# A change to a kernel

A Trainium2 kernel in raw Bass. Each change is traced through the code before it is run; then its result is given, and at the end why.

## The inputs

From the reference program:

~~~python
D_MODEL = 1024
BATCH = 1
SEQ = 256
DEPTH = 2
GRID_W = 64
CTX_LEN = 256
HEAD_DIM = 64
ROPE_BASE = 10000.0
EPS = 1e-6
NEG_INF = -1e30
ATTN_SCALE = HEAD_DIM ** -0.5
Q_BLOCK = 128
CHUNK = 128
A_GROUPS = 4
A_GROUP_DIM = 128
A_WIDTH = A_GROUPS * A_GROUP_DIM
B_HEADS = 4
B_QK_WIDTH = 2 * B_HEADS * HEAD_DIM
B_V_DIM = 2 * HEAD_DIM
B_V_WIDTH = B_HEADS * B_V_DIM
KV_START = 2 * A_WIDTH + B_QK_WIDTH
EVEN_IN = 2 * A_WIDTH + 2 * B_QK_WIDTH + B_V_WIDTH
EVEN_OUT = A_WIDTH + B_V_WIDTH
C_HEADS = 16
C_KV_HEADS = 4
C_GROUP = C_HEADS // C_KV_HEADS
WINDOW = 128
C_Q_WIDTH = C_HEADS * HEAD_DIM
C_KV_WIDTH = C_KV_HEADS * HEAD_DIM
C_IN = C_Q_WIDTH + 2 * C_KV_WIDTH
FFN_HIDDEN = ((8 * D_MODEL + 3 * 256 - 1) // (3 * 256)) * 256
N_EVEN = (DEPTH + 1) // 2
N_ODD = DEPTH // 2
CHUNK_2 = 64
SWA_HEADS = 8
SWA_KV_HEADS = 2
SWA_GROUP = SWA_HEADS // SWA_KV_HEADS
SWA_WINDOW = 128
SWA_WIN_CHUNKS = (SWA_WINDOW + CHUNK_2 - 1) // CHUNK_2
RWKV_HEADS = 4
RWKV_W_RANK = 64
def setup_inputs(seed=0):
    out = dict(first_inputs(seed))
    for name, value in second_inputs(seed + 1).items():
        if name != "x":
            out[name + "_2"] = value
    return out
def setup_inputs(seed=0):
    import zlib
    import numpy as np
    out = dict(_drawn_inputs(seed))
    spreads = {}
    factors = {'norm1_g': 4.962,
     'norm2_g': 4.889,
     'sgu_b': 2.839,
     'diff_lq1': 8.0,
     'diff_lk1': 2.965,
     'diff_lq2': 2.913,
     'diff_subln_g': 6.918,
     'odd_sink': 8.0,
     'swa_sinks_2': 8.0,
     'rwkv_w_up_2': 4.546,
     'rwkv_a0_2': 8.0,
     'rwkv_k_k_2': 6.424,
     'rwkv_k_a_2': 4.824,
     'rwkv_gn_g_2': 5.117,
     'rwkv_gn_b_2': 8.0,
     'gate_bias_2': 4.828,
     'router_b_2': 5.618}
    for name, (base, spread) in spreads.items():
        noise = np.random.default_rng([zlib.crc32(name.encode()), seed]).standard_normal(out[name].shape)
        drawn = base * np.exp(spread * noise) if base else spread * noise
        out[name] = __import__('jax').numpy.asarray(drawn.astype(out[name].dtype))
    for name, factor in factors.items():
        out[name] = (out[name] * factor).astype(out[name].dtype)
    return out
~~~

## The kernel

This version passes the check below. Parts that the changes do not touch are left out, as marked.

~~~python
from contextlib import ExitStack
import numpy as np
import concourse.bass as bass
from concourse import mybir
F32 = mybir.dt.float32
F32R = mybir.dt.float32r
U32 = mybir.dt.uint32
ALU = mybir.AluOpType
ACT = mybir.ActivationFunctionType
AX_X = mybir.AxisListType.X
P = 128
D = 1024
KD = D // P
T = 256
TC = 256
TT = T + TC
# ... lines 17 to 21 left out
CHUNK = 4
RING = 11
SPLIT = 6
AHEAD = 4
# ... lines 26 to 48 left out
def offsets(cols):
    at, out = 0, {}
    for name, width in cols:
        out[name] = (at, at + width)
        at += width
# ... lines 54 to 59 stand in the diff
        a, b = CO[name]
        c[:value.shape[0], a:b] = value.reshape(value.shape[0], -1)
# ... lines 62 to 66 left out
    half = j % 32 < 16
# ... lines 68 to 90 left out
    low = (i // 2 == j // 2) & (i > j)
# ... lines 92 to 100 left out
FILL_INDEX = (2, 3)
FILL_START, FILL_LOW, FILL_NORM, FILL_MATRIX, FILL_LEVEL = 2, 2, 2, 3, 1
# ... lines 103 to 109 stand in the diff
    def tiles(name, idx, cols, k=KD, row=0, width=P):
        for c in cols:
# ... lines 112 to 114 left out
        for kk in range(KD):
# ... lines 116 to 118 left out
        for kk in range(k0, k0 + n):
            for c in range(CHUNK):
                blocks.append(("ada_w", (layer,), kk * P, (CHUNK * group + c) * P, P))
    def ffn(w_up, w_gate_col, w_val, w_val_idx, w_val_col, w_down, idx, didx, row, ada=None):
        pad()
        starts.append(len(blocks) // CHUNK)
        for f in range(FH):
            tiles(w_up, idx, [w_gate_col + f * P])
            tiles(w_val, w_val_idx, [w_val_col + f * P])
            if ada is not None:
                for h in ADA_HALVES[f]:
                    ada_rows(1, 6 * ada + h // 2, h % 2 * (KD // 2), KD // 2)
        for j in range(KD):
# ... lines 132 to 137 stand in the diff
    for g in range(4, 12):
        ada_rows(0, g, 0, KD)
# ... lines 140 to 145 stand in the diff
    for half in range(2):
# ... lines 147 to 152 stand in the diff
            blocks.append((w, (l,), kk * P, (C_DSA + 256, C_DSA + 640), 64))
        tiles(w, (l,), [C_FOX + 768], width=4)
        tiles(w, (l,), [C_SWA + 640])
        for kk in range(KD):
# ... lines 157 to 167 left out
        else:
            for e in range(EXPERTS):
# ... lines 170 to 176 stand in the diff
        def sb(name, *shape, dt=F32):
            return ctx.enter_context(nc.sbuf_tensor(name, [P, *shape], dt))
        def sem(name):
            return ctx.enter_context(nc.semaphore(name))
        ring = sb("ring", RING, CHUNK * P)
        WH, WL = sb("WH", SPLIT, CHUNK * P, dt=F32R), sb("WL", SPLIT, CHUNK * P, dt=F32R)
        X = sb("X", KD, TT)
        par = sb("par", NPAR)
        con = sb("con", NCON)
        smalls = sb("smalls", 160)
        mod = sb("mod", 2, 48, 2)
        modg = sb("modg", 4, KD, 2)
        idx8 = sb("idx8", 2, 8, dt=U32)
        csH, csL = sb("csH", 2 * KD, dt=F32R), sb("csL", 2 * KD, dt=F32R)
        with ExitStack() as feed_forward:
            def ffb(name, *shape, dt=F32):
                return feed_forward.enter_context(nc.sbuf_tensor(name, [P, *shape], dt))
            AH, AL = ffb("AH", KD, TT, dt=F32R), ffb("AL", KD, TT, dt=F32R)
            HH, HL = ffb("HH", FH, TT, dt=F32R), ffb("HL", FH, TT, dt=F32R)
# ... lines 196 to 201 stand in the diff
        NORM, ADA = bank[6], bank[7]
        ROWS = bank[6]
        MEAN = bank[7]
        def pr(name, a=0, b=None):
            lo, hi = PO[name]
            return par[:, lo + a:(hi if b is None else lo + b)]
        def cn(name, a=0, b=None):
            lo, hi = CO[name]
# ... lines 210 to 224 left out
        SQM = view(18432 - 4096, KD, TT)
# ... lines 226 to 232 left out
        SM = view(AT, 2, 512)
# ... lines 234 to 239 left out
        Q0, K0, U0, VG, VV = (view(2048 * n, 4, TT) for n in range(5))
        CAT0 = view(10240, KD, TT)
        VT = view(14336, 4, TT)
# ... lines 243 to 247 left out
        Q1, K1, KD1, V1 = view(0, KD, T), view(2048, 2, TT), view(3072, 4, TT), view(5120, 4, T)
        CAT1 = view(10240, KD, T)
        SQ_, SK, SKD = view(0, 4, T), view(1024, 1, T), view(1280, 2, T)
        FQ, FK, DQ, DQI = view(1792, 2, T), view(2304, 2, T), view(2816, 2, T), view(3328, 2, T)
        DKI, DKD, DKID, FC = view(3840, 1, T), view(4096, 1, T), view(4352, 1, T), view(4608, 4, T)
        SV, FV, DV = view(5632, 2, P), view(5888, 2, T), view(6400, 2, 68)
        RP = view(6656, KD, T)
        DSC, DWK, DMK, DT = view(8704, T), view(8960, T), view(9216, 2, T), view(9728, T)
# ... lines 256 to 277 left out
        IDXF, CWT = small(130, 4), view(W0, 2, 8)
# ... lines 279 to 285 stand in the diff
        a_hi = sem("a_hi")
        act_tmp, cw_done = sem("act_tmp"), sem("cw_done")
        silu_c = sem("silu_c")
        ada_row, ada_copied = sem("ada_row"), sem("ada_copied")
        ada_done, mod_ready = sem("ada_done"), sem("mod_ready")
        n_sq, n_mm, n_root, n_x, n_a = sem("norm_sq"), sem("norm_mm"), sem("norm_root"), sem("norm_x"), sem("norm_a")
        n_mean, n_c = sem("norm_mean"), sem("norm_centred")
        dve_chain, act_chain = sem("dve_chain"), sem("act_chain")
# ... lines 294 to 297 left out
        ready = sem("ready")
# ... lines 299 to 307 left out
        def unit(q, k, nk, mask, sink, vals, dst, last=True, bias=None):
# ... lines 309 to 364 left out
        def head_cols(m):
            h = 2 * (m % 2) + m // 4
            return slice(h * 64, (h + 1) * 64)
# ... lines 368 to 380 stand in the diff
            sp.wait_ge(n_a, 8 * 9)
            sp.dma_start(out, X[:, :, 0:T]).then_inc(out_done, 16)
# ... lines 383 to 389 stand in the diff
                slot, c = (n // CHUNK) % RING, n % CHUNK
                if c == 0:
                    pe.wait_ge(w_loaded[slot], 16 * (n // CHUNK // RING + 1))
                    st["free"] = st["free"] or signal
                return ring[:, slot, c * P:(c + 1) * P]
            def mm(o, l, r, start, stop, end=False, sig=True):
                ins = pe.matmul(o, l, r, start=start, stop=stop)
                if end:
                    ins.then_inc(gemm_done, 1)
                elif st["free"] and sig:
                    ins.then_inc(w_taken, 1)
                    st["free"] = False
                return ins
            def unit_begin():
                u = st["u"]
                if u >= BANKS:
                    pe.wait_ge(gemm_free, val(u - BANKS + 1, UNITS_FFN))
                st["u"] += 1
                return bank[u % BANKS]
            def tile(rhs, k, tt, m=P):
                b = unit_begin()
                for kk in range(k):
# ... lines 412 to 425 stand in the diff
                    pe.matmul(o, wh, lo(kk), start=False, stop=False)
                    ins = pe.matmul(o, wl, hi(kk), start=False, stop=kk == k - 1)
# ... lines 428 to 443 stand in the diff
                for kk in range(k0, k0 + n):
# ... lines 445 to 447 left out
                    if kk < KD - 1:
                        ins.then_inc(w_taken, 1)
# ... lines 450 to 484 left out
            def norm(ni, tt, layer_norm=False):
                SQ = SQN(ni)
                if layer_norm:
                    pe.wait_ge(gemm_free, st["u"])
                    for j in range(KD):
                        ins = pe.matmul(MEAN[:, 0:tt], cn("mean_d"), X[:, j, 0:tt], start=j == 0, stop=j == KD - 1)
                    ins.then_inc(n_mean, 1)
                for j in range(KD):
                    pe.wait_ge(n_sq, KD * ni + j + 1)
                    ins = pe.matmul(NORM[:, 0:tt], cn("mean_d"), SQ[:, j, 0:tt], start=j == 0, stop=j == KD - 1)
                ins.then_inc(n_mm, 1)
# ... lines 496 to 536 left out
            def ready_wait():
                st["ready"] += 1
                pe.wait_ge(ready, st["ready"])
            def pairs(n):
                for i, j in PAIRS[st["p"]:st["p"] + n]:
                    tile(lambda kk: X[:, kk, 0:T], KD, T)
                    tile(lambda kk: CAT2[:, sum(BR_K[:i]) + kk, :], BR_K[i], T)
# ... lines 544 to 551 stand in the diff
                                ada_turn(ROWF)
                            split_rows(h % 2 * (KD // 2), KD // 2)
                for j in range(KD):
                    b = unit_begin()
                    if j == 0:
                        pe.wait_ge(h_lo, val(st["h"] + FH, FH))
                    split_tile(b[:, 0:tt], lambda kk: HH[:, kk, 0:tt], lambda kk: HL[:, kk, 0:tt], FH)
                    if ada is not None and j == 0:
                        ada_turn(ROWF, done=ada == 1)
            def ffn(count, tt):
                skip_to_chunk()
                n0, u0, s0 = st["n"], st["u"], st["s"]
# ... lines 564 to 567 left out
                st["i"] = None
# ... lines 569 to 584 stand in the diff
                pe.wait_ge(gemm_free, u_q + j + 1)
# ... lines 586 to 599 left out
            SQ = SQM
# ... lines 601 to 603 left out
            ready_wait()
# ... lines 605 to 622 stand in the diff
                dup_unit(cn("rot"), t, T)
            ready_wait()
            for kv in range(4):
                dup_unit(cn(f"dup{kv % 2}"), K1[:, kv // 2, :], TT)
            ready_wait()
            attention(units_odd())
            ready_wait()
            for j in range(KD):
# ... lines 631 to 646 stand in the diff
                dup_unit(cn("dup0"), DKI[:, 0, :], T)
                dup_unit(cn("dup1"), DKI[:, 0, :], T)
                ready_wait()
# ... lines 650 to 768 left out
                if l == 1:
# ... lines 770 to 774 left out
                    ready_wait()
# ... lines 776 to 778 left out
                    ins.then_inc(gemm_done, 1)
                    ready_wait()
                    for e in range(EXPERTS):
# ... lines 782 to 791 stand in the diff
            SQ = SQM
            def f(o, i, fn, **kw):
                return nc.scalar.activation(o, i, fn, **kw)
            def copy_rows(row):
# ... lines 796 to 802 stand in the diff
                        act.wait_ge(n_c, KD * (ni - 5) + j + 1)
# ... lines 804 to 809 stand in the diff
                    act.wait_ge(n_x, KD * ni + j + 1)
# ... lines 811 to 818 stand in the diff
                            ins = f(d, d, ACT.Identity, scale=scale(j, s), bias=shift(j, s))
                    ins.then_inc(n_a, 1)
# ... lines 821 to 850 left out
            def gates(l, n):
                for i, j in PAIRS[st["p"]:st["p"] + n]:
# ... lines 853 to 856 left out
                    f(GATE[:, st["p"] % 2, :], bank[c % BANKS][:, 0:T], ACT.Sigmoid,
                      bias=pr(f"gate_b_{l}", i * KD + j, i * KD + j + 1)).then_inc(act_tmp, 1)
# ... lines 859 to 862 left out
            def high_parts(c0, upto):
                while st["c"] < upto:
                    c, s = c0 + st["c"], st["s"] + st["c"]
                    act.wait_ge(w_loaded[c % RING], val(16 * (c // RING + 1), 16 * PART_CHUNKS // RING))
                    if s >= SPLIT:
# ... lines 868 to 876 stand in the diff
                    if ada and q and ADA_HALVES[q - 1][-1] % 2:
                        copy_rows(ROWF)
                    act.wait_ge(gemm_done, val(u + 1, UNITS_FFN))
                    if st["h"] + q >= 2:
                        act.wait_ge(h_lo, val(st["h"] + q - 1, FH))
                    f(TMP[:, q % 2, 0:tt], bank[u % BANKS][:, 0:tt], ACT.Silu).then_inc(act_tmp, 1)
                    high_parts(c0, gate_chunks(q, ada) + 2 + AHEAD)
                    act.wait_ge(gemm_free, val(u + 2, UNITS_FFN))
                    f(HH[:, q, 0:tt], TMP[:, q % 2, 0:tt], ACT.Copy).then_inc(h_hi, 1)
                if ada:
                    high_parts(c0, gate_chunks(FH, ada) - 2 + AHEAD)
                    copy_rows(ROWF)
                high_parts(c0, part_chunks(ada))
            def ffn(k, count, tt, ada=False):
# ... lines 891 to 897 stand in the diff
                        st["tmp"] += FH
# ... lines 899 to 903 left out
                st["u"] = u0 + count * UNITS_FFN
# ... lines 905 to 923 stand in the diff
            f(lam[:, 2:4], lam[:, 0:2], ACT.Exp).then_inc(lam_exp, 1)
            st["u"] = 20
            attention(units_even(), rows=True)
            for h in range(4):
                act.wait_ge(at_out, 8 + 2 * (h + 1))
                f(SQ[:, h, :], CAT0[:, 4 + h, :], ACT.Square).then_inc(diff_sq, 1)
# ... lines 930 to 951 stand in the diff
                act.wait_ge(fox_e, l + 1)
                f(FC[0:4, 3, :], FC[0:4, 3, :], ACT.Ln, bias=1.0).then_inc(fox_ln, 1)
# ... lines 954 to 989 left out
                for j in range(KD):
                    act.wait_ge(n_a, KD * (5 + 2 * l) + j + 1)
                    f(AH[:, j, 0:T], X[:, j, 0:T], ACT.Copy).then_inc(a_hi, 1)
                if l == 1:
                    act.wait_ge(top_v, 1)
                    f(EE[:, 0:2], EE[:, 0:2], ACT.Exp).then_inc(top_e, 1)
# ... lines 996 to 1002 stand in the diff
            st = dict(u=0, a=0, g=0, tmp=0, chain=0, s=0, h=0, p=0, i=None)
            SQ = SQM
            def link(ins):
                st["chain"] += 1
                ins.then_inc(dve_chain, 1)
                dve.wait_ge(dve_chain, st["chain"])
            def take():
                dve.wait_ge(gemm_done, st["u"] + 1)
                st["u"] += 1
                return bank[(st["u"] - 1) % BANKS]
            def free(ins):
                ins.then_inc(gemm_free, 1)
# ... lines 1015 to 1019 left out
            def mark(semaphore):
                n, slot = marks.get(semaphore.name, (0, len(marks)))
                if n:
                    dve.wait_ge(semaphore, n)
                marks[semaphore.name] = (n + 1, slot)
                V.memset(small(140 + slot, 1), 0.0).then_inc(semaphore, 1)
            def go():
                mark(ready)
# ... lines 1028 to 1036 stand in the diff
                        V.tensor_tensor(src[:, j, 0:tt], src[:, j, 0:tt], MEAN[:, 0:tt], ALU.subtract).then_inc(n_c, 1)
                dve.wait_ge(n_root, ni + 1)
                link(V.reciprocal(RS[:, 0:tt], RS[:, 0:tt]))
# ... lines 1040 to 1058 stand in the diff
                link(V.tensor_tensor(RT1[:, 0, :], b, cn("sin"), ALU.mult))
                link(V.tensor_tensor(RT1[:, 1, :], q, cn("cos"), ALU.mult))
# ... lines 1061 to 1101 left out
                        V.tensor_copy(u["dst"], bank[4 + g % 2][b0:b0 + m, 0:P]).then_inc(at_out, 1)
# ... lines 1103 to 1122 left out
            def low_parts(c0, upto):
                while st["c"] < upto:
                    c, s = c0 + st["c"], st["s"] + st["c"]
                    dve.wait_ge(w_hi, val(s + 1, PART_CHUNKS))
                    V.tensor_tensor(WL[:, s % SPLIT, :], ring[:, c % RING, :], WH[:, s % SPLIT, :].bitcast(F32),
                                    ALU.subtract).then_inc(w_taken, 1)
                    st["c"] += 1
# ... lines 1130 to 1138 stand in the diff
                    dve.wait_ge(gemm_done, val(u + 1, UNITS_FFN))
                    dve.wait_ge(act_tmp, val(st["tmp"] + q + 1, FH))
                    if experts:
                        V.tensor_tensor(TMP[:, q % 2, 0:T], TMP[:, q % 2, 0:T], CW[:, st["i"], :], ALU.mult).then_inc(cw_done, 1)
# ... lines 1143 to 1149 left out
                for j in range(KD):
                    u = u0 + 2 * FH + j
                    low_parts(c0, min(part_chunks(ada), gate_chunks(FH, ada) - 2 + -(-FH * (j + 1) // CHUNK) + AHEAD))
                    dve.wait_ge(gemm_done, val(u + 1, UNITS_FFN))
                    dve.wait_ge(gemm_free, val(u - UNITS_FFN + 1, UNITS_FFN))
                    residual(j, bank[u % BANKS], tt, gate)
            def ffn(k, count, tt, gate, ada=False, experts=False):
                c0, u0 = FFN_START[k], st["u"]
# ... lines 1158 to 1164 stand in the diff
                        st["tmp"] += FH
# ... lines 1166 to 1183 left out
            def modulation(l, lo, hi):
                n = 2 * (hi - lo)
                src = ADA[:, 2 * lo:2 * hi].rearrange("p (j s) -> p j s", s=2)
                bias = pr(f"ada_b{l}", lo, hi).unsqueeze(2).broadcast_to([P, hi - lo, 2])
# ... lines 1188 to 1192 left out
            dve.wait_ge(a_hi, 1)
            link(V.tensor_tensor(csL[:, :], cs, csH[:, :].bitcast(F32), ALU.subtract))
# ... lines 1195 to 1203 stand in the diff
            settled()
            dve.wait_ge(gelu_v, 4)
# ... lines 1206 to 1246 left out
            link(V.scalar_tensor_tensor(CAT0[:, 4:8, :], CAT0[:, 4:8, :], lam[:, 6:7], SQ[:, 4:8, :], ALU.mult, ALU.mult))
            go()
# ... lines 1249 to 1263 stand in the diff
                rope(Q1[:, j, :] if j < 8 else K1[:, j - 8, 0:T], j)
# ... lines 1265 to 1270 left out
            go()
# ... lines 1272 to 1287 stand in the diff
                link(V.tensor_scalar(FC[0:4, 0, :], FC[0:4, 1, :], -1.0, None, ALU.mult))
                V.tensor_tensor(FC[0:4, 2, :], FC[0:4, 0, :], FC[0:4, 1, :], ALU.min).then_inc(fox_pre, 1)
# ... lines 1290 to 1313 left out
                    link(V.tensor_tensor(DSC, DSC, cn("chunks", qt * T, (qt + 1) * T), ALU.add))
# ... lines 1315 to 1471 left out
                if l == 1:
# ... lines 1473 to 1495 left out
                    go()
# ... lines 1497 to 1505 stand in the diff
                go()
                assert st["u"] == UB[l]["ffn"], (st["u"], UB)
                if l == 1:
# ... lines 1509 to 1517 stand in the diff
    out = {}
# ... lines 1519 to 1533 left out
def part_chunks(ada):
# ... lines 1535 to 1546 stand in the diff
        if blk is None:
# ... lines 1548 to 1550 left out
        dst = stream[n // CHUNK, :, (n % CHUNK) * P:(n % CHUNK + 1) * P]
        if isinstance(col, tuple):
            ws = width if isinstance(width, tuple) else (width,) * len(col)
            at = 0
# ... lines 1555 to 1559 left out
    par = np.zeros((P, NPAR), np.float32)
    def put(name, v):
        lo, hi = PO[name]
        par[:, lo:hi] = v
# ... lines 1564 to 1591 left out
        lo, hi = PO[f"fbias_{l}"]
# ... lines 1593 to 1595 left out
    xin = np.concatenate([a["x"][0], a["ctx"][0]], 0).T.reshape(KD, P, TT).transpose(1, 0, 2)
# ... lines 1597 to 1604 left out
~~~

## The check

Each version is built for the chip and then run in the instruction-level simulator with its race detector on. The run must end, and the outputs must be finite and agree with the reference within bounds. A version can fail by a data race, a semaphore race, a deadlock, NaN or inf, wrong values, a read of memory that it has not written, or a refusal by the build. The simulator fills memory that was never written with NaN and refuses most reads of bytes that still belong to an earlier tile.

## Change 1, to the kernel above

~~~diff
--- before.py
+++ after.py
@@ -54,6 +54,7 @@
     return out, at
 PO, NPAR = offsets(PARAM_COLS)
 CO, NCON = offsets(CONST_COLS)
+FIRST_PAR, FIRST_CON = PO["final_g"][0], CO["mean_e"][0]
 def constants():
     c = np.zeros((P, NCON), np.float32)
     def put(name, value):
@@ -103,7 +104,7 @@
 FILLED = sum(FILL_INDEX) + FILL_START + FILL_LOW + FILL_NORM + FILL_MATRIX + 10 * FILL_LEVEL
 assert FILLED == 3 * KD
 def stream_plan():
-    blocks, starts = [], []
+    blocks, starts, projections = [], [], []
     def pad():
         while len(blocks) % CHUNK:
             blocks.append(None)
@@ -132,6 +133,7 @@
             tiles(w_down, didx, [j * P], FH, row)
     for g in range(4):
         ada_rows(0, g, 0, KD)
+    projections.append(len(blocks) // CHUNK)
     tiles("even_w_in", (0,), [j * P for j in (*range(4), *range(8, 16))])
     wide("even_w_in", (0,), 512, 4)
     wide("even_w_in", (0,), 2048, 4)
@@ -140,6 +142,7 @@
     tiles("even_w_out", (0,), [j * P for j in range(KD)])
     for half in range(2):
         ffn("ffn_w_in", half * FH * P, "ffn_w_in", (0,), HID + half * FH * P, "ffn_w_out", (0,), (0,), half * FH * P, half)
+    projections.append(len(blocks) // CHUNK)
     tiles("odd_w_qkv", (0,), [j * P for j in range(10)])
     wide("odd_w_qkv", (0,), 1280, 2)
     tiles("odd_w_out", (0,), [j * P for j in range(KD)])
@@ -147,6 +150,7 @@
         ffn("ffn_w_in", half * FH * P, "ffn_w_in", (1,), HID + half * FH * P, "ffn_w_out", (1,), (1,), half * FH * P)
     for l in range(2):
         w = "w_in_2"
+        projections.append(len(blocks) // CHUNK)
         tiles(w, (l,), [C_SWA + j * P for j in range(5)] + [C_RWKV + j * P for j in range(8)]
               + [C_FOX + j * P for j in range(4)] + [C_DSA, C_DSA + P, C_DSA + 384, C_DSA + 512])
         for kk in range(KD):
@@ -170,7 +174,7 @@
                 ffn("exp_w1_2", 0, "exp_w3_2", (0, e), 0, "exp_w2_2", (0, e), (0, e), 0)
     while len(blocks) % (CHUNK * RING):
         blocks.append(None)
-    return blocks, starts
+    return blocks, starts, projections
 def build(nc, stream, params, consts, xin, out):
     rounds = stream.shape[0] // RING
     with ExitStack() as ctx:
@@ -196,6 +200,10 @@
             SQF, RSF = ffb("SQF", KD, TT), ffb("RSF", TT)
             TMP = ffb("TMP", 2, TT)
             ROWF = ffb("ROWF", CHUNK * P)
+        with ExitStack() as projecting:
+            PH = projecting.enter_context(nc.sbuf_tensor("PH", [P, KD, TT], F32R))
+            projecting.enter_context(nc.sbuf_tensor("gap", [P, 10240], F32))
+            PL = projecting.enter_context(nc.sbuf_tensor("PL", [P, KD, TT], F32R))
         A = sb("A", KD, TT)
         S = sb("S", SCR)
         bank = [ctx.enter_context(nc.psum_tensor(f"bank{i}", [P, 512], F32)) for i in range(8)]
@@ -279,7 +287,8 @@
         CWR, OH = view(W0 + 64, T), view(W0 + 320, 2, 8)
         w_loaded = [sem(f"w_loaded{i}") for i in range(RING)]
         w_taken = sem("w_taken")
-        inputs_in = sem("inputs_in")
+        cond_in, first_in, x_in, tables_in = sem("cond_in"), sem("first_in"), sem("x_in"), sem("tables_in")
+        a_lo = sem("a_lo")
         gemm_done, gemm_free = sem("gemm_done"), sem("gemm_free")
         w_hi, split_begun = sem("w_hi"), sem("split_begun")
         h_hi, h_lo = sem("h_hi"), sem("h_lo")
@@ -368,13 +377,20 @@
         block = ctx.enter_context(nc.Block())
         @block.sync
         def _(sp):
-            sp.dma_start(par[:, :], params).then_inc(inputs_in, 16)
+            first_par, first_con = slice(0, FIRST_PAR), slice(0, FIRST_CON)
+            sp.dma_start(par[:, first_par], params[:, first_par]).then_inc(cond_in, 16)
             for s in range(RING):
                 sp.dma_start(ring[:, s, :], stream[s]).then_inc(w_loaded[s], 16)
                 if s == 0:
-                    sp.dma_start(X[:, :, :], xin).then_inc(inputs_in, 16)
-                    sp.dma_start(con[:, :], consts).then_inc(inputs_in, 16)
-            with sp.Fori(1, rounds) as r:
+                    sp.dma_start(con[:, first_con], consts[:, first_con]).then_inc(first_in, 16)
+                if s == 7:
+                    sp.dma_start(X[:, :, :], xin).then_inc(x_in, 16)
+            for n in range(RING, 3 * RING):
+                sp.wait_ge(w_taken, n - RING + 2)
+                sp.dma_start(ring[:, n % RING, :], stream[n]).then_inc(w_loaded[n % RING], 16)
+            sp.dma_start(par[:, FIRST_PAR:], params[:, FIRST_PAR:]).then_inc(tables_in, 16)
+            sp.dma_start(con[:, FIRST_CON:], consts[:, FIRST_CON:]).then_inc(tables_in, 16)
+            with sp.Fori(3, rounds) as r:
                 for s in range(RING):
                     sp.wait_ge(w_taken, r * RING + (s - RING + 2))
                     sp.dma_start(ring[:, s, :], stream[r * RING + s]).then_inc(w_loaded[s], 16)
@@ -383,7 +399,7 @@
             sp.wait_ge(out_done, 16)
         @block.tensor
         def _(pe):
-            st = dict(n=0, u=0, a=0, g=0, s=0, h=0, ada=0, p=0, free=False, i=None, ready=0)
+            st = dict(n=0, u=0, a=0, g=0, s=0, h=0, ada=0, p=0, alo=0, free=False, i=None, ready=0)
             def val(x, per):
                 return x if st["i"] is None else st["i"] * per + x
             def weight(n, signal=True):
@@ -412,14 +428,16 @@
                     w = weight(st["n"])
                     mm(b[0:m, 0:tt], w[:, 0:m], rhs(kk), kk == 0, kk == k - 1, kk == k - 1)
                     st["n"] += 1
-            def split_tile(o, hi, lo, k):
+            def split_tile(o, hi, lo, k, fresh=False):
                 for kk in range(k):
+                    if fresh:
+                        pe.wait_ge(a_lo, st["alo"] + kk + 1)
                     n, s = st["n"], st["s"]
                     c = slice(n % CHUNK * P, (n % CHUNK + 1) * P)
                     first = n % CHUNK == 0
                     if first:
                         pe.wait_ge(w_taken, val(n // CHUNK + 1, PART_CHUNKS))
-                    wh, wl = WH[:, s % SPLIT, c], WL[:, s % SPLIT, c]
+                    wh, wl = (W[:, s % SPLIT, c][:, 0:o.shape[0]] for W in (WH, WL))
                     ins = pe.matmul(o, wh, hi(kk), start=kk == 0, stop=False)
                     if first:
                         ins.then_inc(split_begun, 1)
@@ -428,16 +446,29 @@
                     st["n"] += 1
                     st["s"] += n % CHUNK == CHUNK - 1
                 ins.then_inc(gemm_done, 1)
-            def tok_tiles(src, tiles, n):
-                n0 = st["n"]
-                for t in range(tiles):
-                    b = unit_begin()
-                    for kk in range(KD):
-                        w = weight(n0 + kk * n, signal=t == tiles - 1)
-                        slot, c = ((n0 + kk * n) // CHUNK) % RING, (n0 + kk * n) % CHUNK
-                        w = ring[:, slot, c * P:(c + n) * P]
-                        mm(b[:, 0:n * P], src(kk, t), w, kk == 0, kk == KD - 1, kk == KD - 1)
-                st["n"] = n0 + KD * n
+            def projection(tt, m=P, fresh=False):
+                split_tile(unit_begin()[0:m, 0:tt], lambda kk: PH[:, kk, 0:tt], lambda kk: PL[:, kk, 0:tt], KD, fresh)
+                if fresh:
+                    st["alo"] += KD
+            def split_tok_tiles(tiles, n):
+                units = [unit_begin()[:, 0:n * P] for _ in range(tiles)]
+                for kk in range(KD):
+                    at, s = st["n"] % CHUNK * P, st["s"]
+                    first = at == 0
+                    if first:
+                        pe.wait_ge(w_taken, st["n"] // CHUNK + 1)
+                    wh, wl = (W[:, s % SPLIT, at:at + n * P] for W in (WH, WL))
+                    for t, o in enumerate(units):
+                        tok = slice(t * P, (t + 1) * P)
+                        ins = pe.matmul(o, PH[:, kk, tok], wh, start=kk == 0, stop=False)
+                        if first and t == 0:
+                            ins.then_inc(split_begun, 1)
+                        pe.matmul(o, PL[:, kk, tok], wh, start=False, stop=False)
+                        ins = pe.matmul(o, PH[:, kk, tok], wl, start=False, stop=kk == KD - 1)
+                        if kk == KD - 1:
+                            ins.then_inc(gemm_done, 1)
+                    st["n"] += n
+                    st["s"] += st["n"] % CHUNK == 0
             def skip_to_chunk():
                 st["n"] += -st["n"] % CHUNK
             def ada_rows(k0, n):
@@ -544,8 +575,9 @@
                 st["p"] += n
             def ffn_part(tt, u0, ada=None):
                 for f in range(FH):
-                    for _ in range(2):
-                        split_tile(unit_begin()[:, 0:tt], lambda kk: AH[:, kk, 0:tt], lambda kk: AL[:, kk, 0:tt], KD)
+                    for half in range(2):
+                        split_tile(unit_begin()[:, 0:tt], lambda kk: AH[:, kk, 0:tt], lambda kk: AL[:, kk, 0:tt], KD,
+                                   fresh=ada == 0 and f == half == 0)
                     if ada is not None:
                         for h in ADA_HALVES[f]:
                             if h and h % 2 == 0:
@@ -569,16 +601,16 @@
                 st["n"], st["u"], st["s"] = n0 + count * PART_CHUNKS * CHUNK, u0 + count * UNITS_FFN, s0 + count * PART_CHUNKS
                 st["h"] += count * FH
             pe.wait_ge(silu_c, 1)
+            pe.wait_ge(first_in, 16)
             for g in range(4):
                 ada_rows(0, KD)
                 ada_turn(ROWM, done=g == 3)
             norm(0, TT)
             for j in range(12):
-                if j == 0:
-                    pe.wait_ge(n_a, 8)
-                tile(lambda kk: A[:, kk, :], KD, TT)
-            tok_tiles(lambda kk, t: A[:, kk, t * P:(t + 1) * P], 4, 4)
-            tok_tiles(lambda kk, t: A[:, kk, t * P:(t + 1) * P], 4, 4)
+                projection(TT, fresh=j == 0)
+            split_tok_tiles(4, 4)
+            split_tok_tiles(4, 4)
+            pe.wait_ge(tables_in, 32)
             u_q = 4
             for j in range(8):
                 t = (Q0 if j < 4 else K0)[:, j % 4, 0:T]
@@ -605,18 +637,17 @@
             for j in range(KD):
                 tile(lambda kk: CAT0[:, kk, :], KD, TT)
             norm(1, TT)
-            ready_wait()
             skip_to_chunk()
             for part in range(2):
                 ffn_part(TT, st["u"], ada=part)
                 st["h"] += FH
+                if part == 0:
+                    st["alo"] += KD
             norm(2, TT)
-            pe.wait_ge(n_a, 24)
             u_q = st["u"]
             for j in range(10):
-                tt = T if j < 8 else TT
-                tile(lambda kk: A[:, kk, 0:tt], KD, tt)
-            tok_tiles(lambda kk, t: A[:, kk, t * P:(t + 1) * P], 4, 2)
+                projection(T if j < 8 else TT, fresh=j == 0)
+            split_tok_tiles(4, 2)
             for j in range(10):
                 t = Q1[:, j, :] if j < 8 else K1[:, j - 8, 0:T]
                 pe.wait_ge(gemm_free, u_q + j + 1)
@@ -631,16 +662,16 @@
                 tile(lambda kk: CAT1[:, kk, :], KD, T)
             norm(3, T)
             ready_wait()
+            st["alo"] += KD
             ffn(2, T)
             norm(4, T)
-            pe.wait_ge(n_a, 40)
             for l in range(2):
                 for j in range(22):
-                    tile(lambda kk: X[:, kk, 0:T], KD, T)
-                tile(lambda kk: X[:, kk, 0:T], KD, T, m=4)
-                tok_tiles(lambda kk, t: X[:, kk, t * P:(t + 1) * P], 2, 1)
-                tok_tiles(lambda kk, t: X[:, kk, t * P:(t + 1) * P], 2, 1)
-                tok_tiles(lambda kk, t: X[:, kk, t * P:(t + 1) * P], 2, 2)
+                    projection(T, fresh=j == 0)
+                projection(T, m=4)
+                split_tok_tiles(2, 1)
+                split_tok_tiles(2, 1)
+                split_tok_tiles(2, 2)
                 ready_wait()
                 dup_unit(cn("dup0"), SK[:, 0, :], T)
                 dup_unit(cn("dup1"), SK[:, 0, :], T)
@@ -782,10 +813,9 @@
                         dup_unit(sel8[0:8, e, :], CWR[0:8, :], T)
                     ready_wait()
                 ready_wait()
+                st["alo"] += KD
                 ffn(2 if l == 0 else EXPERTS, T)
                 norm(6 + 2 * l, T, layer_norm=True)
-                if l == 0:
-                    pe.wait_ge(n_a, 8 * 7)
         @block.scalar
         def _(act):
             st = dict(u=0, a=0, g=0, tmp=0, s=0, h=0, ada=0, p=0, used=[0, 0], i=None)
@@ -796,7 +826,7 @@
                 act.wait_ge(ada_row, st["ada"] + 1)
                 f(row[0:2, :], ROWS[0:2, :], ACT.Copy).then_inc(ada_copied, 1)
                 st["ada"] += 1
-            def norm(ni, tt, src, dst, scale, shift, eps, split=False, rows=0):
+            def norm(ni, tt, src, dst, scale, shift, eps, split=False, rows=0, ahead=None):
                 SQ, RS = SQN(ni), RSN(ni)
                 for j in range(KD):
                     if ni >= 5:
@@ -804,6 +834,9 @@
                     f(SQ[:, j, 0:tt], src[:, j, 0:tt], ACT.Square).then_inc(n_sq, 1)
                 for _ in range(rows):
                     copy_rows(ROWM)
+                if ahead is not None:
+                    st["c"] = 0
+                    high_parts(ahead, AHEAD)
                 act.wait_ge(n_mm, ni + 1)
                 f(RS[:, 0:tt], NORM[:, 0:tt], ACT.Sqrt, bias=eps).then_inc(n_root, 1)
                 for j in range(KD):
@@ -811,8 +844,8 @@
                     for s in range(tt // T):
                         d = dst[:, j, s * T:(s + 1) * T]
                         if split:
-                            ins = f(AH[:, j, s * T:(s + 1) * T], SQ[:, j, s * T:(s + 1) * T], ACT.Identity,
-                                    scale=scale(j, s), bias=shift(j, s))
+                            ins = f(split[:, j, s * T:(s + 1) * T], SQ[:, j, s * T:(s + 1) * T], ACT.Identity,
+                                    bias=shift(j, s))
                         elif shift is None:
                             ins = f(d, d, ACT.Copy, scale=scale(j, s))
                         else:
@@ -868,9 +901,10 @@
                         act.wait_ge(split_begun, val(s - SPLIT + 2, PART_CHUNKS))
                     f(WH[:, s % SPLIT, :], ring[:, c % RING, :], ACT.Copy).then_inc(w_hi, 1)
                     st["c"] += 1
-            def ffn_part(c0, tt, ada):
+            def ffn_part(c0, tt, ada, kept=False):
                 u0 = st["u"]
-                st["c"] = 0
+                if not kept:
+                    st["c"] = 0
                 for q in range(FH):
                     u = u0 + 2 * q
                     high_parts(c0, gate_chunks(q, ada) + AHEAD)
@@ -891,7 +925,7 @@
                 c0, u0 = FFN_START[k], st["u"]
                 if ada:
                     for part in range(count):
-                        ffn_part(FFN_START[k + part], tt, True)
+                        ffn_part(FFN_START[k + part], tt, True, kept=part == 0)
                         st["u"] += UNITS_FFN
                         st["s"] += part_chunks(True)
                         st["h"] += FH
@@ -905,19 +939,24 @@
                 st["s"] += count * PART_CHUNKS
                 st["h"] += count * FH
                 st["tmp"] += count * FH
-            act.wait_ge(inputs_in, 48)
+            act.wait_ge(cond_in, 16)
             f(cs, pr("cvec"), ACT.Silu).then_inc(silu_c, 1)
             act.wait_ge(silu_c, 1)
             f(csH[:, :], cs, ACT.Copy).then_inc(a_hi, 1)
             norm_mod = lambda l, n: (lambda j, s: modg[:, 2 * l + n, j, s:s + 1])
             norm_sh = lambda l, n: (lambda j, s: mod[:, l, 24 * n + j, s:s + 1])
-            norm(0, TT, X, A, norm_mod(0, 0), norm_sh(0, 0), pr("eps6"), rows=4)
+            act.wait_ge(x_in, 16)
+            norm(0, TT, X, A, None, norm_sh(0, 0), pr("eps6"), split=PH, rows=4, ahead=PROJ_START[0])
+            high_parts(PROJ_START[0], 16)
             for j in range(4):
                 act.wait_ge(gemm_free, j + 1)
                 f(U0[:, j, :], U0[:, j, :], ACT.Gelu)
+            high_parts(PROJ_START[0], 36)
             for t in range(4):
                 act.wait_ge(gemm_free, 12 + t + 1)
                 f(VT[:, t, :], VT[:, t, :], ACT.Gelu).then_inc(gelu_v, 1)
+            high_parts(PROJ_START[0], 40)
+            st["s"] += 40
             act.wait_ge(v_var, 1)
             f(VRS, VRS, ACT.Sqrt, bias=pr("eps6")).then_inc(v_root, 1)
             act.wait_ge(lam_sum, 1)
@@ -930,22 +969,29 @@
             act.wait_ge(diff_var, 1)
             f(SQ[:, 4:8, :], SQ[:, 4:8, :], ACT.Sqrt, bias=pr("eps6")).then_inc(diff_root, 1)
             act.wait_ge(gemm_free, 20 + 8 + 4 + 4 + 8)
-            norm(1, TT, X, A, norm_mod(0, 1), norm_sh(0, 1), pr("eps6"), split=True)
+            norm(1, TT, X, A, None, norm_sh(0, 1), pr("eps6"), split=AH, ahead=FFN_START[0])
             st["u"] = 44
             ffn(0, 2, TT, ada=True)
             act.wait_ge(gemm_free, st["u"])
             act.wait_ge(mod_ready, 1)
-            norm(2, TT, X, A, norm_mod(1, 0), norm_sh(1, 0), pr("eps6"))
+            norm(2, TT, X, A, None, norm_sh(1, 0), pr("eps6"), split=PH, ahead=PROJ_START[1])
+            high_parts(PROJ_START[1], 24)
+            st["s"] += 24
             st["u"] += 10 + 4 + 10 + 4
             SINK = lambda h: pr("odd_sink", h, h + 1)
             attention(units_odd())
             st["u"] += KD
             act.wait_ge(gemm_free, st["u"])
-            norm(3, T, X, A, norm_mod(1, 1), norm_sh(1, 1), pr("eps6"), split=True)
+            norm(3, T, X, A, None, norm_sh(1, 1), pr("eps6"), split=AH)
             ffn(2, 2, T)
             act.wait_ge(gemm_free, st["u"])
-            norm(4, T, X, X, lambda j, s: pr("final_g", j, j + 1), None, pr("eps6"))
+            norm(4, T, X, X, lambda j, s: pr("final_g", j, j + 1), None, pr("eps6"), ahead=PROJ_START[2])
             for l in range(2):
+                for j in range(KD):
+                    act.wait_ge(n_a, KD * (4 + 2 * l) + j + 1)
+                    f(PH[:, j, 0:T], X[:, j, 0:T], ACT.Copy).then_inc(a_hi, 1)
+                high_parts(PROJ_START[2 + l], 54)
+                st["s"] += 54
                 SINK = lambda h: pr(f"sinks_{l}", h, h + 1)
                 act.wait_ge(fox_pre, l + 1)
                 f(FC[0:4, 3, :], FC[0:4, 2, :], ACT.Exp).then_inc(fox_e, 1)
@@ -996,7 +1042,7 @@
                 st["u"] = UB[l]["ffn"]
                 ffn(4 + 2 * l, 2 if l == 0 else EXPERTS, T)
                 norm(6 + 2 * l, T, X, X, lambda j, s: pr(f"ln2g_{l}", j, j + 1),
-                     lambda j, s: pr(f"ln2b_{l}", j, j + 1), pr("eps5"))
+                     lambda j, s: pr(f"ln2b_{l}", j, j + 1), pr("eps5"), ahead=PROJ_START[3] if l == 0 else None)
         @block.vector
         def _(dve):
             V = nc.vector
@@ -1028,9 +1074,11 @@
             def copy_units(dsts, m=P):
                 for d in dsts:
                     free(V.tensor_copy(d, take()[0:d.shape[0], 0:d.shape[1]]))
-            def norm(ni, tt, src, dst, split=None):
+            def norm(ni, tt, src, dst, split=None, ahead=None):
                 SQ, RS = SQN(ni), RSN(ni)
-                dst = SQ if split else dst
+                if ahead is not None:
+                    st["c"] = 0
+                    low_parts(ahead, AHEAD)
                 if ni >= 5:
                     dve.wait_ge(n_mean, ni - 4)
                     for j in range(KD):
@@ -1040,19 +1088,39 @@
                 if ni >= 5:
                     dve.wait_ge(n_c, KD * (ni - 4))
                 for j in range(KD):
-                    V.tensor_tensor(dst[:, j, 0:tt], src[:, j, 0:tt], RS[:, 0:tt], ALU.mult).then_inc(n_x, 1)
+                    if split:
+                        for s in range(tt // T):
+                            cols = slice(s * T, (s + 1) * T)
+                            ins = V.scalar_tensor_tensor(SQ[:, j, cols], src[:, j, cols], split[0](j, s), RS[:, cols],
+                                                         ALU.mult, ALU.mult)
+                    else:
+                        ins = V.tensor_tensor(dst[:, j, 0:tt], src[:, j, 0:tt], RS[:, 0:tt], ALU.mult)
+                    ins.then_inc(n_x, 1)
                 if split:
-                    scale, shift = split
-                    dve.wait_ge(n_x, KD * (ni + 1))
+                    gain, shift, high, low = split
                     for j in range(KD):
+                        dve.wait_ge(n_a, KD * ni + j + 1)
                         for s in range(tt // T):
-                            ins = V.tensor_scalar(TMP[:, j % 2, s * T:(s + 1) * T], SQ[:, j, s * T:(s + 1) * T],
-                                                  scale(j, s), shift(j, s), ALU.mult, ALU.add)
-                        link(ins)
-                        dve.wait_ge(n_a, KD * ni + j + 1)
-                        ins = V.tensor_tensor(AL[:, j, 0:tt], TMP[:, j % 2, 0:tt], AH[:, j, 0:tt].bitcast(F32), ALU.subtract)
-                        link(ins)
-                    go()
+                            cols = slice(s * T, (s + 1) * T)
+                            ins = V.scalar_tensor_tensor(low[:, j, cols], SQ[:, j, cols], shift(j, s),
+                                                         high[:, j, cols].bitcast(F32), ALU.add, ALU.subtract)
+                        ins.then_inc(a_lo, 1)
+            def projections(k, outs):
+                c0, end, total = PROJ_START[k], 0, sum(x[1] for x in outs)
+                for d, chunks, put in outs:
+                    end += chunks
+                    low_parts(c0, int(min(total, -(-end // 1) + AHEAD)))
+                    b = take()[0:d.shape[0], 0:d.shape[1]]
+                    free(V.tensor_copy(d, b) if put is None else put(d, b))
+                st["s"] += int(total)
+            def input_low(low, n0):
+                high = PH if low is PL else AH
+                for j in range(KD):
+                    dve.wait_ge(a_hi, n0 + j + 1)
+                    V.tensor_tensor(low[:, j, 0:T], X[:, j, 0:T], high[:, j, 0:T].bitcast(F32),
+                                    ALU.subtract).then_inc(a_lo, 1)
+            def tok(dsts, chunks):
+                return [(d, chunks if i == 0 else 0, None) for i, d in enumerate(dsts)]
             def rope(q, j):
                 b = take()[:, 0:T]
                 dve.wait_ge(gemm_free, st["u"] - 1)
@@ -1130,9 +1198,10 @@
             def hidden_low(q, tt):
                 dve.wait_ge(h_hi, val(st["h"] + q + 1, FH))
                 V.tensor_tensor(HL[:, q, 0:tt], TMP[:, q % 2, 0:tt], HH[:, q, 0:tt].bitcast(F32), ALU.subtract).then_inc(h_lo, 1)
-            def ffn_part(c0, tt, gate, ada, experts):
+            def ffn_part(c0, tt, gate, ada, experts, kept=False):
                 u0, h = st["u"], tt // 2
-                st["c"] = 0
+                if not kept:
+                    st["c"] = 0
                 for q in range(FH):
                     u = u0 + 2 * q + 1
                     low_parts(c0, gate_chunks(q, ada) + 2 + AHEAD)
@@ -1158,7 +1227,7 @@
                 dve.wait_ge(gemm_done, u0)
                 if ada:
                     for part in range(count):
-                        ffn_part(FFN_START[k + part], tt, gate, True, False)
+                        ffn_part(FFN_START[k + part], tt, gate, True, False, kept=part == 0)
                         st["u"] += UNITS_FFN
                         st["s"] += part_chunks(True)
                         st["h"] += FH
@@ -1195,9 +1264,11 @@
             dve.wait_ge(ada_done, 1)
             modulation(0, 0, 16)
             link(gains(0, 0, "n1g"))
-            norm(0, TT, X, A)
-            copy_units([U0[:, j, :] for j in range(4)] + [Q0[:, j, :] for j in range(4)] + [K0[:, j, :] for j in range(4)])
-            copy_units([VT[:, t, :] for t in range(4)] + [VV[:, t, :] for t in range(4)])
+            norm(0, TT, X, A, (lambda j, s: modg[:, 0, j, s:s + 1], lambda j, s: mod[:, 0, j, s:s + 1], PH, PL),
+                 ahead=PROJ_START[0])
+            projections(0, [(d[:, j, :], 2, None) for d in (U0, Q0, K0) for j in range(4)]
+                        + tok([VT[:, t, :] for t in range(4)], KD) + tok([VV[:, t, :] for t in range(4)], KD))
+            dve.wait_ge(tables_in, 32)
             settled()
             for j in range(8):
                 rope((Q0 if j < 4 else K0)[:, j % 4, 0:T], j)
@@ -1249,15 +1320,18 @@
             for j in range(KD):
                 residual(j, take(), TT, lambda j, s: mod[:, 0, 16 + j, s:s + 1])
             settled()
-            norm(1, TT, X, A, (lambda j, s: modg[:, 1, j, s:s + 1], lambda j, s: mod[:, 0, 24 + j, s:s + 1]))
+            norm(1, TT, X, A, (lambda j, s: modg[:, 1, j, s:s + 1], lambda j, s: mod[:, 0, 24 + j, s:s + 1], AH, AL),
+                 ahead=FFN_START[0])
             ffn(0, 2, TT, lambda j, s: mod[:, 0, 40 + j, s:s + 1], ada=True)
             dve.wait_ge(ada_done, 3)
             modulation(1, 0, 48)
             link(gains(1, 0, "n1g"))
             gains(1, 1, "n2g").then_inc(mod_ready, 1)
             settled()
-            norm(2, TT, X, A)
-            copy_units([Q1[:, j, :] for j in range(8)] + [K1[:, j, :] for j in range(2)] + [V1[:, t, :] for t in range(4)])
+            norm(2, TT, X, A, (lambda j, s: modg[:, 2, j, s:s + 1], lambda j, s: mod[:, 1, j, s:s + 1], PH, PL),
+                 ahead=PROJ_START[1])
+            projections(1, [(Q1[:, j, :], 2, None) for j in range(8)] + [(K1[:, j, :], 2, None) for j in range(2)]
+                        + tok([V1[:, t, :] for t in range(4)], 4))
             link(V.tensor_scalar(nsink[:, 0:16], pr("odd_sink"), -1.0, None, ALU.mult))
             settled()
             for j in range(10):
@@ -1272,16 +1346,19 @@
             for j in range(KD):
                 residual(j, take(), T, lambda j, s: mod[:, 1, 16 + j, s:s + 1])
             settled()
-            norm(3, T, X, A, (lambda j, s: modg[:, 3, j, s:s + 1], lambda j, s: mod[:, 1, 24 + j, s:s + 1]))
+            norm(3, T, X, A, (lambda j, s: modg[:, 3, j, s:s + 1], lambda j, s: mod[:, 1, 24 + j, s:s + 1], AH, AL))
+            go()
             ffn(2, 2, T, lambda j, s: mod[:, 1, 40 + j, s:s + 1])
             settled()
-            norm(4, T, X, X)
+            norm(4, T, X, X, ahead=PROJ_START[2])
             for l in range(2):
-                copy_units([SQ_[:, j, :] for j in range(4)] + [SK[:, 0, :]] + [RP[:, j, :] for j in range(8)]
-                           + [FQ[:, j, :] for j in range(2)] + [FK[:, j, :] for j in range(2)]
-                           + [DQ[:, j, :] for j in range(2)] + [DQI[:, j, :] for j in range(2)] + [DKI[:, 0, :]])
-                free(V.tensor_scalar(FC[0:4, 1, :], take()[0:4, 0:T], pr(f"fbias_{l}")[0:4], None, ALU.add))
-                copy_units([SV[:, t, :] for t in range(2)] + [DV[:, t, :] for t in range(2)] + [FV[:, t, :] for t in range(2)])
+                input_low(PL, 1 + 2 * KD * l)
+                tiles_ = [SQ_[:, j, :] for j in range(4)] + [SK[:, 0, :]] + [RP[:, j, :] for j in range(8)]
+                tiles_ += [x[:, j, :] for x in (FQ, FK, DQ, DQI) for j in range(2)] + [DKI[:, 0, :]]
+                projections(2 + l, [(d, 2, None) for d in tiles_]
+                            + [(FC[0:4, 1, :], 2, lambda d, b: V.tensor_scalar(d, b, pr(f"fbias_{l}")[0:4], None, ALU.add))]
+                            + tok([SV[:, t, :] for t in range(2)], 2) + tok([DV[:, t, :] for t in range(2)], 2)
+                            + tok([FV[:, t, :] for t in range(2)], 4))
                 link(V.tensor_scalar(nsink[:, 0:8], pr(f"sinks_{l}"), -1.0, None, ALU.mult))
                 settled()
                 go()
@@ -1497,9 +1574,7 @@
                     copy_units([CW[:, e, :] for e in range(EXPERTS)])
                     settled()
                     go()
-                for j in range(KD):
-                    dve.wait_ge(a_hi, 1 + KD * l + j + 1)
-                    link(V.tensor_tensor(AL[:, j, 0:T], X[:, j, 0:T], AH[:, j, 0:T].bitcast(F32), ALU.subtract))
+                input_low(AL, 1 + 2 * KD * l + KD)
                 for j in range(KD):
                     ins = V.tensor_scalar(X[:, j, 0:T], X[:, j, 0:T], ALPHA, None, ALU.mult)
                 link(ins)
@@ -1509,9 +1584,7 @@
                     assert st["tmp"] == UB["tmp_experts"], (st, UB)
                 ffn(4 + 2 * l, 2 if l == 0 else EXPERTS, T, None, experts=l == 1)
                 settled()
-                norm(6 + 2 * l, T, X, X)
-                if l == 0:
-                    dve.wait_ge(n_a, 8 * 7)
+                norm(6 + 2 * l, T, X, X, ahead=PROJ_START[3] if l == 0 else None)
 def _unit_bases():
     u = 20 + 8 + 4 + 4 + KD + 2 * UNITS_FFN
     u += 10 + 4 + 10 + 4 + KD + 2 * UNITS_FFN
@@ -1535,12 +1608,12 @@
     return gate_chunks(FH, ada) - 2 + FH * KD // CHUNK
 UB = _unit_bases()
 PART_CHUNKS = part_chunks(False)
-FFN_START = stream_plan()[1]
+FFN_START, PROJ_START = stream_plan()[1:]
 def kernel(**inputs):
     import concourse.bacc as bacc
     from concourse.bass_utils import run_bass_kernel_spmd as run
     a = {k: np.asarray(v) for k, v in inputs.items()}
-    plan, _ = stream_plan()
+    plan = stream_plan()[0]
     chunks = len(plan) // CHUNK
     stream = np.zeros((chunks, P, CHUNK * P), np.float32)
     for n, blk in enumerate(plan):
~~~

### Trace

1. The hunks, in order.
 - `FIRST_PAR`, `FIRST_CON` cut `par` and `con` in two; `stream_plan` also returns `projections`, four chunk starts.
 - Three allocations `PH`, `gap`, `PL` under `projecting`, freed before `A` and `S`.
 - `inputs_in` becomes `cond_in`, `first_in`, `x_in`, `tables_in`; new `a_lo`. SP unrolls rounds 1 and 2 and then loads the tables.
 - PE: `split_tile` gains `fresh`; `projection` and `split_tok_tiles` replace `tile` and `tok_tiles`; counter `alo`; one `ready_wait` goes.
 - ACT: `norm` gains `ahead` and `split=PH/AH`; `high_parts` calls between the projections; `kept` in `ffn_part`; copies of `X` into `PH`.
 - DVE: `norm` gains `ahead` and writes `low`; `projections`, `input_low`, `tok`; one `go()` moves; the last norms lose a wait.

2. Space and overlap. In words, `AH` is 0-4096, `AL` 4096-8192, `HH` to 13824, `HL` to 19456. `PH` is 0-4096, `PL` 14336-18432. With `A` at 0 and `S` at 4096, `PH` lies on `A` and `PL` on `S` 10240-14336, exactly `CAT0`. Does a projection write its own input? Even outputs `Q0..VV` end at 10240, `VT` starts at 14336; layer outputs end at `RP` 8704. They miss `PL`. `VT` overlies `SQM`, but DVE writes it after its own low pass, which waited `n_a`, and between the two stands its `gemm_done` wait on PE, which had waited for that pass's `a_lo`.

3. Chunk counts. Even: 12 tiles × 8 = 96 blocks = 24 chunks, and two wides of 32 blocks = 8 each: 40, matching `high_parts(PROJ_START[0], 40)` and the DVE list 24 + 8 + 8. Odd: 20 + 4 = 24. Layer: 44 + 2 + 2 + 2 + 4 = 54, the same on ACT and DVE. A part is 66 chunks, a multiple of RING 11 and SPLIT 6, so slot numbers stay aligned in the loops.

4. Even projection, run by hand. DVE item j needs `low_parts` up to 2(j+1)+4, whose last chunk 2j+5 needs `split_begun` 2j+1, that is chunk 2j, the first of unit j. At item 6 (18 chunks) ACT must be past 16, and so needs `gemm_free` 4, which item 3 gave. At `VT[0]` the bound is 36, and chunk 35 needs chunk 30 begun; low parts up to 31 suffice. At `VV[0]` the bound is 40, after ACT's waits on `gemm_free` 13 to 16, given by the four `VT` copies. This stretch advances.

5. `a_lo` and `a_hi`. Norm 0 gives 8, norm 1 gives 16, norm 2 gives 24, norm 3 gives 32, then 8 per `input_low`; `st["alo"]` adds 8 at each matching place. `a_hi` is 1, then 16 per layer, and `input_low(PL, 1 + 2*KD*l)` with `AL` 8 later agrees. The removed `ready_wait` of norm 1 pairs with the `go()` taken out of `norm`; norm 3 keeps both.

6. Operands. `scalar_tensor_tensor` takes `[P,1]` scalars from `modg` and `mod` and two SBUF tensors starting at partition 0, so its inputs share a quadrant, as the Trainium skill on the Vector engine advises. The low pass re-reads `SQ` only after `n_a`, which ACT raises after `n_x`, so the same-engine read has a semaphore behind it. `tables_in` is awaited at its full 32.

7. Now the `ahead` calls against each engine's order inside `norm`. For ni < 5: ACT does Squares with no wait on DVE, then `high_parts(ahead, AHEAD)`; DVE does `low_parts(ahead, AHEAD)`, each step `dve.wait_ge(w_hi, ...)`, then waits `n_root`. ACT reaches its high parts without DVE, so norms 0, 1, 2 and 4 move on. The ring and WH waits hold too: at norm 1, s = 43 needs `split_begun` 39 of 40.

8. Which norm with ni ≥ 5 gets `ahead`? `norm(6 + 2 * l, ..., ahead=PROJ_START[3] if l == 0 else None)` on both engines: ni = 6.
 - DVE enters norm 6 and runs `st["c"] = 0; low_parts(ahead, AHEAD)` first. Its first step waits `w_hi` for the first chunk of layer 1's projection. Only after that come the `n_mean` wait and the subtracts with `.then_inc(n_c, 1)`.
 - ACT enters norm 6 with the loop over j, and because `ni >= 5` it runs `act.wait_ge(n_c, KD * (ni - 5) + j + 1)`, that is 9 at j = 0. Its `high_parts(ahead, AHEAD)`, the writer of that `w_hi`, stands after all eight Squares.

9. Could an earlier count satisfy either wait? Norm 5 leaves `n_c` at 8 (its DVE wait is `KD * (ni - 4)` = 8), so 9 must come from norm 6's first subtract on DVE. `w_hi` rises by one per `high_parts` chunk; ACT's calls before this stop at the end of the FFN, whose count DVE has consumed, so s+1 names a chunk not yet split. Does another engine raise either one? PE raises `n_mean`, `n_mm`, `gemm_done`, `split_begun` and `w_taken`, none of these two. Each engine issues its own stream in order, so ACT cannot reach its high parts early.

10. Remaining places. Norm 8 has `ahead=None` and would be free of this; norm 5 is not given `ahead` in the printed lines. Whether `FIRST_CON` falls after every constant used early cannot be told, as the column lists are left out.

11. Weighing. Steps 2 to 6 turn up no race, wrong count or illegal operand. Step 8 is a closed cycle, DVE waiting on `w_hi` from ACT and ACT on `n_c` from DVE, on every schedule, at the end of layer 0 of the second half. The forecast is a deadlock there.

Verdict before the run: it deadlocks (chance of passing: 3 in 100).

### Result

The version deadlocked.

~~~text
DeadlockException: Deadlock detected!
simulate(): machine quiescent with 57 timeline(s) still parked — deadlock:
  core 0 I-15325: parked on SemWait { wait: SyncWait { sync_type: semaphore, id: 137, ant_name: Some("norm_centred"), wait_mode: sem_ge_imm, wait_value: Some(9), wait_reg: None }, receive_overhead_ns: 8 }
  core 0 I-20695: parked on SemWait { wait: SyncWait { sync_type: semaphore, id: 119, ant_name: Some("w_hi"), wait_mode: sem_ge_imm, wait_value: Some(611), wait_reg: None }, receive_overhead_ns: 7 }
[cut]
~~~

## Why change 1 failed

Another version passed the same check. Against the failing version:

~~~diff
--- before.py
+++ after.py
@@ -1076,13 +1076,13 @@
                     free(V.tensor_copy(d, take()[0:d.shape[0], 0:d.shape[1]]))
             def norm(ni, tt, src, dst, split=None, ahead=None):
                 SQ, RS = SQN(ni), RSN(ni)
-                if ahead is not None:
-                    st["c"] = 0
-                    low_parts(ahead, AHEAD)
                 if ni >= 5:
                     dve.wait_ge(n_mean, ni - 4)
                     for j in range(KD):
                         V.tensor_tensor(src[:, j, 0:tt], src[:, j, 0:tt], MEAN[:, 0:tt], ALU.subtract).then_inc(n_c, 1)
+                if ahead is not None:
+                    st["c"] = 0
+                    low_parts(ahead, AHEAD)
                 dve.wait_ge(n_root, ni + 1)
                 link(V.reciprocal(RS[:, 0:tt], RS[:, 0:tt]))
                 if ni >= 5:
~~~

The two parked waits name the cycle. In `norm`, DVE runs `low_parts(ahead, AHEAD)` before the `ni >= 5` block that subtracts the mean with `.then_inc(n_c, 1)`. ACT does the opposite: its Square loop first waits `act.wait_ge(n_c, KD * (ni - 5) + j + 1)`, and `high_parts(ahead, AHEAD)`, the writer of `w_hi`, follows that loop.

Only `ni` = 6 meets both conditions, through `ahead=PROJ_START[3] if l == 0 else None`. ACT parks on `norm_centred` ≥ 8·1 + 1 = 9, since norm 5 left 8. DVE parks on `w_hi` ≥ 611. Chunks split earlier are 40 + 2·114 + 24 + 2·66 + 54 + 2·66 = 610, so 611 is the first chunk of layer 1's projection. Neither engine can reach the instruction that frees the other.

The repair moves the `if ahead` block below the subtracts. ACT then gets `n_c` up to 16, leaves its Squares and splits the chunks that DVE awaits, which cures the cycle.

The deciding rule is in the code: two in-order instruction streams wait on each other crosswise. A chip would hang too, because the Trainium skill on debugging hangs names an unsatisfiable set of semaphore waits as a cause (not run).

The trace in hindsight. Step 8 decided it, and step 9 shut out an earlier count meeting either wait; the message confirms both waits and the value 9. The result leaves open step 10's doubt about `FIRST_CON`, which rested on left-out column lists, but the passing version keeps that split, so the check raised nothing there. The passes of steps 2 to 6 are likewise kept unchanged in the passing version.

To carry over. When prefetch work is added inside a routine that two engines share, compare its place on each engine with the other waits of that routine, for every branch such as `ni >= 5`. A producer behind a wait and a consumer ahead of the matching increment close a cycle.
